# A change to a kernel

A Trainium2 kernel in raw Bass. Each change is traced through the code before it is run; then its result is given, and at the end why.

## The inputs

From the reference program:

~~~python
D_MODEL = 1024
BATCH = 1
SEQ = 256
DEPTH = 2
CONV_DIM = 512
CONV_WIDTH = 31
SB_HEADS = 8
SB_HEAD_DIM = 64
SB_DIM = SB_HEADS * SB_HEAD_DIM
SB_BLOCK = 128
GLA_HEADS = 4
GLA_DK = 128
GLA_DV = 128
GLA_KDIM = GLA_HEADS * GLA_DK
GLA_VDIM = GLA_HEADS * GLA_DV
GLA_GATE_RANK = 16
GLA_GATE_TAU = 16.0
GLA_CHUNK = 64
N_BRANCH = 3
IN_SIZES = (2 * CONV_DIM, 3 * SB_DIM, GLA_KDIM, GLA_KDIM, GLA_VDIM, GLA_VDIM, GLA_GATE_RANK, N_BRANCH * D_MODEL)
IN_COLS = 2 * CONV_DIM + 3 * SB_DIM + 2 * GLA_KDIM + 2 * GLA_VDIM + GLA_GATE_RANK + N_BRANCH * D_MODEL
D_FF = 2816
N_EXPERTS = 8
TOP_K = 2
D_FF_EXPERT = 3584
N_ADA = 6
EPS = 1e-6
kernel_name = 'hybrid_gated_conv_stickbreak_gla_moe'
_drawn_inputs = setup_inputs
def setup_inputs(seed: int = 0) -> dict:
    key = jax.random.key(seed)
    ks = iter(jax.random.split(key, 40))
    def nrm(shape, scale):
        return jax.random.normal(next(ks), shape, jnp.float32) * scale
    def gain(shape):
        return 1.0 + nrm(shape, 0.02)
    L = DEPTH
    ND = (DEPTH + 1) // 2
    NM = DEPTH // 2
    return {
        'x': nrm((BATCH, SEQ, D_MODEL), 1.0),
        'c': nrm((BATCH, D_MODEL), 1.0),
        'ada_w': nrm((L, D_MODEL, N_ADA * D_MODEL), 0.5 * D_MODEL ** -0.5),
        'ada_b': nrm((L, N_ADA * D_MODEL), 0.02),
        'mix_pre_g': gain((L, D_MODEL)),
        'mix_post_g': gain((L, D_MODEL)),
        'ffn_pre_g': gain((L, D_MODEL)),
        'ffn_post_g': gain((L, D_MODEL)),
        'w_in': nrm((L, D_MODEL, IN_COLS), D_MODEL ** -0.5),
        'gla_a2': nrm((L, GLA_GATE_RANK, GLA_KDIM), GLA_GATE_RANK ** -0.5),
        'gla_a_b': nrm((L, GLA_KDIM), 0.02),
        'conv_dw': nrm((L, CONV_WIDTH, CONV_DIM), CONV_WIDTH ** -0.5),
        'conv_dw_b': nrm((L, CONV_DIM), 0.02),
        'conv_ln_g': gain((L, CONV_DIM)),
        'conv_ln_b': nrm((L, CONV_DIM), 0.02),
        'gla_norm_g': gain((L, GLA_VDIM)),
        'w_conv_out': nrm((L, CONV_DIM, D_MODEL), CONV_DIM ** -0.5),
        'w_sb_out': nrm((L, SB_DIM, D_MODEL), SB_DIM ** -0.5),
        'w_gla_out': nrm((L, GLA_VDIM, D_MODEL), GLA_VDIM ** -0.5),
        'w_o': nrm((L, D_MODEL, D_MODEL), D_MODEL ** -0.5),
        'ffn_w_gate': nrm((ND, D_MODEL, D_FF), D_MODEL ** -0.5),
        'ffn_w_up': nrm((ND, D_MODEL, D_FF), D_MODEL ** -0.5),
        'ffn_w_down': nrm((ND, D_FF, D_MODEL), D_FF ** -0.5),
        'router_w': nrm((NM, D_MODEL, N_EXPERTS), D_MODEL ** -0.5),
        'moe_w_gate': nrm((NM, N_EXPERTS, D_MODEL, D_FF_EXPERT), D_MODEL ** -0.5),
        'moe_w_up': nrm((NM, N_EXPERTS, D_MODEL, D_FF_EXPERT), D_MODEL ** -0.5),
        'moe_w_down': nrm((NM, N_EXPERTS, D_FF_EXPERT, D_MODEL), D_FF_EXPERT ** -0.5),
    }
def setup_inputs(seed=0):
    import zlib
    import numpy as np
    out = dict(_drawn_inputs(seed))
    spreads = {}
    factors = {'mix_post_g': 2.83,
     'ffn_post_g': 4.062,
     'gla_a_b': 8.0,
     'conv_dw_b': 4.358,
     'conv_ln_g': 3.386,
     'gla_norm_g': 8.0}
    for name, (base, spread) in spreads.items():
        noise = np.random.default_rng([zlib.crc32(name.encode()), seed]).standard_normal(out[name].shape)
        drawn = base * np.exp(spread * noise) if base else spread * noise
        out[name] = __import__('jax').numpy.asarray(drawn.astype(out[name].dtype))
    for name, factor in factors.items():
        out[name] = (out[name] * factor).astype(out[name].dtype)
    return out
~~~

## The kernel

This version passes the check below. Parts that the changes do not touch are left out, as marked.

~~~python
from contextlib import ExitStack
import concourse.bass as bass
import numpy as np
from concourse import mybir
F32 = mybir.dt.float32
F32R = mybir.dt.float32r
BF16 = mybir.dt.bfloat16
I32 = mybir.dt.int32
U32 = mybir.dt.uint32
ALU = mybir.AluOpType
ACT = mybir.ActivationFunctionType
P = 128
D = 1024
T = 256
DEPTH = 2
KC = D // P
CONV = 512
TAPS = 31
SB_HEADS, SB_DH = 8, 64
GLA_HEADS, GLA_D = 4, 128
CH = 64
RANK = 16
D_FF = 2816
# ... lines 24 to 31 left out
LAG = 2
WBANKS = 3
# ... lines 34 to 37 left out
PAIRS = D_FF // 256
FIRST = 8
# ... lines 40 to 52 left out
def plan():
    units = []
    for k in range(KC):
        units += [("ada", 0, 0, k), ("zk", 0, k, 0)]
    for layer in range(DEPTH):
        later = [("ada", 0, 1, k) for k in range(KC)] + [("ada", 0, 2, k) for k in range(4)]
# ... lines 59 to 66 left out
        for q in range(4):
            units.append(("wo", layer, q, 0))
            if layer == 0 and q:
                units.append(later.pop(0))
        if layer == 0:
            later = [("ada", 0, 2, k) for k in range(4, KC)]
# ... lines 73 to 82 stand in the diff
    return units
def ada_groups(g, k):
# ... lines 85 to 89 left out
W_UNITS = [u for u in PLAN if u[0] != "ada"]
N_W = len(W_UNITS)
POS = {u: n for n, u in enumerate(PLAN)}
ADA_EARLY = [u for u in PLAN if u[0] == "ada" and POS[u] < POS["z", 0, 27, 0]]
# ... lines 94 to 102 stand in the diff
    for w, u in enumerate(W_UNITS):
        if u[0] == "zk" or u[0] == "z" and u[2] < 28:
            own = (0, 1, 2)
            if u[2] == 0:
                last[2] = w - 1
        elif u[0] in ("z", "out"):
            own = (0, 1)
        else:
            own = (0, 1, 3)
            if u[:1] + u[2:3] == ("wo", 0):
                last[3] = w - 1
        slot[u] = min(own, key=lambda i: last[i])
        freed[u] = last[slot[u]] + 1
        last[slot[u]] = w
    return slot, freed
SLOT, FREED = slots()
MOE_SLOTS = [SLOT[u] for u in W_UNITS[-3:]]
assert len(set(MOE_SLOTS)) == 3
VECS = {}
# ... lines 122 to 130 left out
A_H = A_X + 2048
A_GATES = A_H + 2048
A_Y = A_GATES + 6144
YW = TAPS - 1 + T
A_SQ = A_Y + 4 * YW
# ... lines 136 to 141 left out
A_ST = A_GG + 1024
# ... lines 143 to 146 left out
C_MOD = A_CONST + 4 * P
C_VEC = C_MOD + DEPTH * 80
C_DEC = C_VEC + N_VEC
C_EPS = C_DEC + 16
A_END = C_EPS + 8
def program(nc, x_t, vecs, c_row, glr_w, a2, router, stream, experts, out_t):
    with ExitStack() as ctx:
        def sb(name, shape, dt=F32):
            return ctx.enter_context(nc.sbuf_tensor(name, shape, dt))
        def sem(name):
            return ctx.enter_context(nc.semaphore(name))
        raw = sb("raw", [P, RAW, WORDS])
        w_hi2 = sb("w_hi", [P, SPLIT, WORDS], F32R)
        w_lo2 = sb("w_lo", [P, SPLIT, WORDS], F32R)
        ar = sb("arena", [P, A_END])
        acts = sb("acts", [P, 10240 + SHIFT], F32R)
        w_hi = [w_hi2[:, 0, :], w_hi2[:, 1, :], acts[:, 4096:6144], acts[:, 6144:8192]]
        w_lo = [w_lo2[:, 0, :], w_lo2[:, 1, :], acts[:, 8192:10240], acts[:, 8192:10240]]
# ... lines 165 to 170 left out
        bank = [ctx.enter_context(nc.psum_tensor(f"bank{i}", [P, 512], F32)) for i in range(8)]
        WB = bank[0:3]
        Z = bank[3:5]
        O = bank[5:7]
        M = bank[7]
        def area(at, *dims):
            n = int(np.prod(dims))
            v = ar[:, at:at + n]
            if len(dims) == 2:
                return v.rearrange("p (a b) -> p a b", a=dims[0])
            if len(dims) == 3:
                return v.rearrange("p (a b c) -> p a b c", a=dims[0], b=dims[1])
            return v
# ... lines 184 to 188 left out
        def f32(ap):
            return ap.bitcast(F32)
        x = area(A_X, KC, T)
        hf = area(A_H, KC, T)
# ... lines 193 to 196 left out
        squares = area(A_GATES + 2048, KC, T)
# ... lines 198 to 200 left out
        ypad = area(A_Y, 4, YW)
# ... lines 202 to 204 left out
        sig = [area(A_ST + 512 * i, 2, T) for i in range(2)]
# ... lines 206 to 210 left out
        gla_o, gla_sq = area(A_SK, 4, T), area(A_ST, 4, T)
        ident, ones = area(C_ID, P), area(C_ONES, P)
# ... lines 213 to 219 stand in the diff
        SH_M, SC_M, G_M, SH_F, SC_F, G_F, A_M, P_M, A_F, P_F = range(10)
        def vec(layer, name):
            at, n = VECS[name]
            at += C_VEC + V_LAYER * layer
            return ar[:, at:at + n]
        h_hi, h_lo = split_area(0, KC, T), split_area(2048, KC, T)
# ... lines 226 to 229 left out
        silu_g = [area(A_Y, 2, T), area(A_Y + 512, 2, T)]
        prod = [area(A_SQ, 2, T), area(A_SQ + 512, 2, T)]
        def bcast(row, n):
            return row.unsqueeze(1).to_broadcast([P, n, T])
# ... lines 234 to 241 left out
        both = area(A_GQ + 640, 2, 2, 8)
# ... lines 243 to 257 left out
        def flat(buffer):
            return buffer.rearrange("p a b -> p (a b)")[:, 0:384]
# ... lines 260 to 266 stand in the diff
        consumed = sem("unit_consumed")
        bank_read = [sem(f"bank_read_{i}") for i in range(8)]
# ... lines 269 to 272 left out
        consts, pad_zeroed = sem("constants_written"), sem("pad_zeroed")
        cond_loaded, cond_spread, cond_ready = sem("cond_loaded"), sem("cond_spread"), sem("cond_ready")
# ... lines 275 to 280 stand in the diff
        arg_ready, att_ready, o_ready = sem("stick_arg_ready"), sem("stick_att_ready"), sem("stick_o_ready")
        mask_written = sem("mask_written")
# ... lines 283 to 298 left out
        y_copied, x_updated = sem("y_copied"), sem("x_updated")
# ... lines 300 to 316 left out
        def mixer_units(layer):
            first = [("z", 0, u, 0) for u in range(FIRST if layer == 0 else 0)]
            return first + [u for u in W_UNITS if u[1] == layer and u[0] in ("z", "out", "wo")]
        def mixer_place(u):
            return mixer_units(u[1]).index(u)
        BANKS = {("z", 0, u, 0): [(u, 0)] for u in range(FIRST)}
# ... lines 323 to 334 left out
        FFN_UNITS = [u for u in W_UNITS if u[0] in ("gate", "up", "down")]
        def two(ap):
            return ap.rearrange("p (a b) -> p a b", a=2)
        def wait_done(eng, u):
            if u in WPOS:
                eng.wait_ge(consumed, WPOS[u] + 1)
            elif u[2] < FIRST - 1:
                eng.wait_ge(columns_done, u[2] + 1)
            else:
                eng.wait_ge(consumed, FIRST)
        def wait_read(eng, u):
            for b, before in BANKS[u]:
                eng.wait_ge(bank_read[b], before + 1)
        def moe_unit(step, k, rounds=0):
# ... lines 349 to 354 stand in the diff
            with eng.If(n > 0):
                with eng.Fori(0, n) as j:
                    expert = eng.value_load(ints[0:1, bass.ds(j + 1, 1)], min_val=0, max_val=N_EXP - 1)
                    body(j + N_EXP, expert)
                eng.nop()
            return n + N_EXP
        @block.sync
        def _(sp):
            def load(n, value, src):
                sp.wait_ge(raw_taken, value)
                sp.dma_start(raw[:, n % RAW, :], src).then_inc(loaded[n % RAW], 16)
# ... lines 366 to 451 left out
        def _(act):
            steps, norms = [0], [0]
            def link(ins):
                steps[0] += 1
                ins.then_inc(act_step, 1)
                act.wait_ge(act_step, steps[0])
            def write_hi(u):
                slot = POS[u] % RAW
                act.wait_ge(loaded[slot], 16 * (POS[u] // RAW + 1))
                if FREED[u]:
                    act.wait_ge(consumed, FREED[u])
                act.activation(w_hi[SLOT[u]], raw[:, slot, :], ACT.Copy).then_inc(hi_written, 1)
# ... lines 464 to 468 left out
            def norm(sums=M):
                norms[0] += 1
                act.wait_ge(norm_sum, norms[0])
                link(act.activation(rt, sums[:, 0:T], ACT.Ln, bias=eps, scale=1.0 / D))
                act.activation(rs, rt, ACT.Exp, scale=-0.5).then_inc(norm_root, 1)
            def square_x(updates):
                for q in range(4):
                    if updates:
                        act.wait_ge(x_updated, KC * (updates - 1) + 2 * q + 2)
                    else:
                        act.wait_ge(x_loaded[q // 2], 16)
                    act.activation(squares[:, 2 * q:2 * q + 2, :], x[:, 2 * q:2 * q + 2, :],
                                   ACT.Square).then_inc(norm_squares, 1)
# ... lines 482 to 498 stand in the diff
                    act.activation(h_hi[:, 2 * q:2 * q + 2, :], merged[:, 2 * q:2 * q + 2, :],
                                   ACT.Copy).then_inc(merged_hi, 1)
            def copy_unit(u, to, func=ACT.Copy, scale=1.0):
                wait_done(act, u)
                b = BANKS[u][0][0]
# ... lines 504 to 510 stand in the diff
                    to = sv[:, :, 256 * h:256 * h + 256] if part == 2 else (sq, sk)[part][:, 2 * h:2 * h + 2, :]
                    copy_unit(u, to, scale=SB_DH ** -0.5 if part == 0 else 1.0)
                elif u[0] == "z" and 10 <= i < Z_UNITS:
                    part, h = divmod(i - 10, 2)
                    to = gv[:, :, 256 * h:256 * h + 256] if part == 2 else \
                        (gq, gk, None, gg)[part][:, 2 * h:2 * h + 2, :]
                    copy_unit(u, to, scale=GLA_D ** -0.5 if part == 0 else 1.0)
                elif u[0] == "z" and i >= Z_UNITS:
                    j = i - Z_UNITS
                    if j == 10 and layer == 0:
                        act.wait_ge(raw_taken, POS[ADA_EARLY[-1]] + 1)
                        act.wait_ge(cond_ready, 2)
                    if j == 8:
                        act.wait_ge(la_ready, 2 * layer + 2)
                    copy_unit(u, gates[:, 2 * j:2 * j + 2, :])
                elif u[0] == "wo":
                    if i == 36:
                        act.wait_ge(s_split, 4 * (layer + 1))
                        root_ahead()
                    q = i - 36
                    act.wait_ge(consumed, WPOS[u] + 1)
                    act.activation(squares[:, 2 * q:2 * q + 2, :], two(bank[BANKS[u][0][0]]),
                                   ACT.Square).then_inc(norm_squares, 1)
                    copy_unit(u, y[:, 2 * q:2 * q + 2, :])
# ... lines 535 to 548 left out
            def log_a(layer, half):
# ... lines 550 to 552 left out
                for k in range(2):
                    h = 2 * half + k
                    act.activation(cum[:, h, :], M[:, T * k:T * k + T], ACT.Abs,
                                   bias=vec(layer, "gla_a_b")[:, h:h + 1]).then_inc(la_read, 1)
                    act.activation(gap[:, h, :], M[:, T * k:T * k + T], ACT.Relu,
                                   bias=neg_b[:, h:h + 1], scale=-1.0).then_inc(la_read, 1)
# ... lines 559 to 570 stand in the diff
                    stick_att(layer, i - 12)
                if 0 <= i - 11 < SB_HEADS:
# ... lines 573 to 575 left out
                if i == 21:
# ... lines 577 to 579 left out
                    act.activation(cum, cum, ACT.Ln, bias=1.0).then_inc(soft_ready, 1)
# ... lines 581 to 630 left out
            def dense_norm():
                root_ahead()
                for q in range(4):
                    if q < 3:
                        act.wait_ge(down_done, q + 1)
                    else:
                        act.wait_ge(consumed, WPOS[FFN_UNITS[-1]] + 1)
                    act.activation(squares[:, 2 * q:2 * q + 2, :], two(FB[q]),
                                   ACT.Square).then_inc(norm_squares, 1)
                norm()
            def mixer_norms(layer):
# ... lines 642 to 651 stand in the diff
                act.wait_ge(consumed, w - SPLIT)
                act.activation(expert_hi[s], raw[:, slot, :], ACT.Copy).then_inc(hi_written, 1)
            act.preload_act_table(ACT.Silu)
# ... lines 655 to 658 left out
            act.activation(cond[0][:, 512:D], bank[2][:, :], ACT.Silu).then_inc(cond_ready, 1)
# ... lines 660 to 667 left out
            for layer in range(DEPTH):
                units = mixer_units(layer)
                if layer == 0:
                    hook(layer, 1)
                    write_hi(units[FIRST])
                    for i in (0, 2, 4, 5, 6, 7):
                        evacuate(layer, i, units[i])
                        if i == 2:
                            hook(layer, 6)
                for i in range(0 if layer else FIRST, len(units)):
                    if i == LATE:
# ... lines 679 to 686 stand in the diff
                        hook(layer, i)
                    if layer == 0 and i == FIRST + 1:
# ... lines 689 to 701 stand in the diff
                        if i == 1:
                            mixer_norms(layer)
# ... lines 704 to 766 left out
        def _(dve):
            steps, norms = [0], [0]
            def link(ins):
                steps[0] += 1
                ins.then_inc(dve_step, 1)
                dve.wait_ge(dve_step, steps[0])
# ... lines 773 to 820 left out
            def split(hi, lo, src, done, value):
                link(dve.tensor_copy(hi, src))
                dve.tensor_tensor(lo, src, f32(hi), ALU.subtract).then_inc(done, 1)
# ... lines 824 to 827 left out
            def scale_chunk(layer, a, c):
                dve.scalar_tensor_tensor(hf[:, c, :], x[:, c, :], mod(layer, a)[:, c:c + 1], rs,
                                         ALU.mult, ALU.mult).then_inc(h_scaled, 1)
            def split_chunk(count, c):
# ... lines 832 to 865 stand in the diff
                for n in range(2):
                    for c in range(3):
                        first = (4, 4, 6)[c] if layer else FIRST + 1
                        k = TAPS * (i - first) // (26 - first) + n
# ... lines 870 to 872 left out
                        src, acc = ypad[:, c, k:k + T], conv_acc[:, c, :]
                        if k == 0:
                            ins = dve.tensor_scalar(acc, src, w, vec(layer, "conv_dw_b")[:, c:c + 1],
                                                    ALU.mult, ALU.add)
                        else:
                            dve.wait_ge(conv_taps, taps_done[c])
                            ins = dve.scalar_tensor_tensor(acc, src, w, acc, ALU.mult, ALU.add)
# ... lines 880 to 931 left out
            def merge(layer, i, u):
# ... lines 933 to 938 left out
                for j in range(2):
                    q = 2 * half + j
                    bk, before = BANKS[u][j]
                    g, m = gates[:, 8 * b + 2 * q:8 * b + 2 * q + 2, :], merged[:, 2 * q:2 * q + 2, :]
                    dve.tensor_tensor(m if b == 1 else g, two(bank[bk]), g, ALU.mult).then_inc(bank_read[bk], 1)
                    if b == 2:
                        dve.wait_ge(bank_read[bk], before + 1)
                        dve.wait_ge(branch_added, 4 * layer + q + 1)
                        dve.tensor_tensor(m, m, g, ALU.add).then_inc(merged_pair, 1)
            def hook(layer, i):
# ... lines 949 to 954 left out
                if i == 3:
# ... lines 956 to 962 stand in the diff
                if i == 26:
# ... lines 964 to 979 left out
                if i == 30:
                    dve.wait_ge(consumed, WPOS["z", layer, 27, 0] + 1)
# ... lines 982 to 987 left out
                if i in (35, 36):
                    for q in (2 * i - 70, 2 * i - 69):
                        dve.wait_ge(merged_hi, 4 * layer + q + 1)
                        dve.tensor_tensor(h_lo[:, 2 * q:2 * q + 2, :], merged[:, 2 * q:2 * q + 2, :],
                                          f32(h_hi[:, 2 * q:2 * q + 2, :]), ALU.subtract).then_inc(s_split, 1)
# ... lines 993 to 999 stand in the diff
                dve.tensor_tensor(expert_lo[s], raw[:, slot, :], f32(expert_hi[s]),
                                  ALU.subtract).then_inc(raw_taken, 1)
# ... lines 1002 to 1020 left out
            for layer in range(DEPTH):
                units = mixer_units(layer)
                if layer == 0:
                    take(units[FIRST])
                    for h in range(2):
# ... lines 1026 to 1037 stand in the diff
                    if i != LATE:
                        hook(layer, i)
                if layer == 0:
                    for i, u in enumerate(FFN_UNITS):
# ... lines 1042 to 1067 stand in the diff
                    moe_lo(0, 0)
# ... lines 1069 to 1075 stand in the diff
                    dve.tensor_scalar(to[:, P * t:P * t + P], iota, places_f[:, col], w[:, col],
                                      ALU.is_equal, ALU.mult).then_inc(ready, 1)
# ... lines 1078 to 1199 left out
        def _(pe):
            norms = [0]
            pe.wait_ge(consts, 5)
            def parts(slot, hi=w_hi, lo=w_lo):
                return ((hi[slot], True), (hi[slot], False), (lo[slot], True))
            def norm_sums(first=0, last=4, squares=squares, sums=M):
                for q in range(first, last):
                    pe.wait_ge(norm_squares, 4 * norms[0] + q + 1)
                    for c in (2 * q, 2 * q + 1):
                        mm = pe.matmul(sums[:, 0:T], ones, squares[:, c, :], start=(c == 0), stop=(c == KC - 1),
                                       skip_group_check=True)
                if last == 4:
                    mm.then_inc(norm_sum, 1)
                    norms[0] += 1
            def keep_warm(u, count):
                wait_read(pe, u)
                for _ in range(count):
                    pe.matmul(bank[BANKS[u][0][0]][:, :], ones, area(C_ID, 4 * P), start=True, stop=True)
            def begin(u):
                pe.wait_ge(raw_taken, POS[u] + 1)
                for b, before in BANKS[u]:
                    if before:
                        pe.wait_ge(bank_read[b], before)
                return SLOT[u]
            def project(u, hi, lo, ready=None, before=0, chunks=1):
                s = begin(u)
                out = two(bank[BANKS[u][0][0]])
                for k in range(KC):
                    if ready is not None:
                        pe.wait_ge(ready, before + k // chunks + 1)
                    for c in range(2):
                        for n, (w, high) in enumerate(parts(s)):
                            mm = pe.matmul(out[:, c, :], w[:, 256 * k + P * c:256 * k + P * c + P],
                                           (hi if high else lo)[:, k, :],
# ... lines 1234 to 1253 stand in the diff
                pe.wait_ge(hi_written, WPOS[u] + 1)
                pe.wait_ge(first_high, k + 1)
                for n, (w, h) in enumerate(((w_hi[s], h_hi), (w_lo[s], h_hi), (w_hi[s], h_lo))):
                    if n == 1:
                        pe.wait_ge(raw_taken, POS[u] + 1)
                    if n == 2:
                        pe.wait_ge(h_split, k + 1)
# ... lines 1261 to 1378 left out
            def gla_out(layer):
                pe.wait_ge(st_ready, layer + 1)
                pe.wait_ge(sc_masked, layer + 1)
                for h in range(GLA_HEADS):
# ... lines 1383 to 1387 left out
                    for j in range(1, 4):
                        mm = pe.matmul(out[:, CH * j:CH * j + CH], states[j - 1][:, P * h:P * h + P],
                                       e_in[:, h, CH * j:CH * j + CH], start=False, stop=(j == 3),
                                       skip_group_check=True)
# ... lines 1392 to 1398 left out
            def conv_sums(layer, src, ready, value, done):
                pe.wait_ge(ready, value)
                pe.wait_ge(pool_taps, TAPS * (layer + 1))
                for c in range(4):
# ... lines 1403 to 1409 stand in the diff
                if 0 <= i - 12 < SB_HEADS:
                    stick_o(layer, i - 12)
# ... lines 1412 to 1440 left out
            for _ in range(10):
                pe.matmul(bank[0][:, :], ones, area(C_ID, 4 * P), start=True, stop=True)
            pe.wait_ge(norm_root, 1)
            for k in range(KC):
                project_rows(k)
# ... lines 1446 to 1461 stand in the diff
                        b = u[2]
# ... lines 1463 to 1469 left out
                    elif u[2] == 0:
                        project(u, h_hi, h_lo, s_split, 4 * layer, 2)
                    else:
                        project(u, h_hi, h_lo)
                    hook(layer, i)
# ... lines 1475 to 1490 stand in the diff
                pe.wait_ge(h_ready, 3 * KC + k + 1)
                for t in range(2):
                    mm = pe.matmul(Z[0][:, 8 * t:8 * t + 8], hf[:, k, P * t:P * t + P], router_sb[:, k, :],
                                   start=(k == 0 and t == 0), stop=(k == KC - 1), skip_group_check=True)
# ... lines 1495 to 1614 left out
    for layer in range(DEPTH):
# ... lines 1616 to 1626 left out
    for n, (kind, layer, a, b) in enumerate(PLAN):
# ... lines 1628 to 1653 left out
        units = []
# ... lines 1655 to 1685 left out
~~~

## The check

Each version is built for the chip and then run in the instruction-level simulator with its race detector on. The run must end, and the outputs must be finite and agree with the reference within bounds. A version can fail by a data race, a semaphore race, a deadlock, NaN or inf, wrong values, a read of memory that it has not written, or a refusal by the build. The simulator fills memory that was never written with NaN and refuses most reads of bytes that still belong to an earlier tile.

## Change 1, to the kernel above

~~~diff
--- before.py
+++ after.py
@@ -73,10 +73,9 @@
             later += [("ada", 1, g, k) for g in range(3) for k in range(KC)]
             for t in range(PAIRS + 1):
                 if t < PAIRS:
-                    between = later[:1] if t else []
-                    later = later[len(between):]
-                    units += [("gate", 0, t, 0)] + between + [("up", 0, t, 0)] + later[:1]
-                    later = later[1:]
+                    n = 1 if t > 1 else 0
+                    units += [("gate", 0, t, 0)] + later[:n] + [("up", 0, t, 0)] + later[n:2 * n]
+                    later = later[2 * n:]
                 if t:
                     units += [("down", 0, t - 1, 0)] + later[:1]
                     later = later[1:]
@@ -94,9 +93,9 @@
 WPOS = {u: n for n, u in enumerate(W_UNITS)}
 LATE = 36
 MERGES = {m + 1: m for m in range(30, 36)}
-def ahead(i, n):
-    if i < 3:
-        return [i]
+def ahead(layer, i, n):
+    if layer and i < 3:
+        return ([0, 1], [2], [])[i]
     return [j for j in ((i, i + 1) if i == 3 else (i + 1,)) if j < n]
 def slots():
     slot, freed, last = {}, {}, [-1] * 4
@@ -213,7 +212,8 @@
         l_neg, neg = area(C_LNEG, P), area(C_NEG, P)
         rs, rt = area(C_RS, T), area(C_RT, T)
         decay = area(C_DEC, 4, 4)
-        eps = area(C_EPS, 8)[:, 0:1]
+        eps, shifted = area(C_EPS, 8)[:, 0:1], area(C_EPS + 4, 4)
+        shift_parts = sb("shift_parts", [P, KC, 2], F32R)
         def mod(layer, i):
             at = C_MOD + 80 * layer + 8 * i
             return ar[:, at:at + 8]
@@ -260,7 +260,7 @@
         SCATTER = (bank[2], bank[3], bank[7], bank[4])
         FB = Z + O
         TURNS = (0, 2, 1, 3)
-        ADA_TURN = (5, 7, 10)
+        ADA_TURN = (6, 9)
         loaded = [sem(f"unit_loaded_{i}") for i in range(RAW)]
         hi_written = sem("hi_written")
         raw_taken = sem("raw_unit_taken")
@@ -275,6 +275,9 @@
         dve_step, act_step, pool_step = sem("dve_step"), sem("act_step"), sem("pool_step")
         norm_squares, norm_sum, norm_root = sem("norm_squares"), sem("norm_sum"), sem("norm_root")
         h_scaled, h_ready, h_split = sem("h_scaled"), sem("h_ready"), sem("h_split")
+        shift_split, shift_done = sem("shift_split"), sem("shift_products_done")
+        early_high, early_split, early_read = sem("early_high"), sem("early_split"), sem("early_chunk_read")
+        first_gate = sem("first_gate_ready")
         first_high = sem("first_h_high")
         lr_ready, lr_copied = sem("low_rank_ready"), sem("low_rank_copied")
         z_ready, ln_ready, sp_ready = sem("stick_z_ready"), sem("stick_ln_ready"), sem("stick_sp_ready")
@@ -349,6 +352,12 @@
             n, w = N_UNITS + k, N_W + k
             landed = step * (16 * EU // RAW) + rounds * 16 + 16 * (n // RAW + 1)
             return n % RAW, landed, MOE_SLOTS[k % 3], step * EU + rounds * RAW + w
+        EARLY = (FFN_UNITS[0:2], mixer_units(1)[0:2])
+        def wait_early(eng, n, c):
+            if c < KC - 1:
+                eng.wait_ge(early_read, (KC - 1) * n + c + 1)
+            else:
+                eng.wait_ge(consumed, WPOS[EARLY[n][1]] + 1)
         def over_steps(eng, body):
             eng.wait_ge(list_ready, 1)
             n = eng.value_load(ints[0:1, 0:1], min_val=0, max_val=3)
@@ -482,17 +491,31 @@
             def norm_x(updates):
                 square_x(updates)
                 norm()
-            def shift(layer, b, count, split_too=True):
+            def high_ahead_of_root(layer, a, n, updates, u):
                 for c in range(KC):
-                    shift_chunk(layer, b, count, c, split_too)
-            def shift_chunk(layer, b, count, c, split_too=True):
+                    act.wait_ge(x_updated, KC * (updates - 1) + c + 1)
+                    act.activation(h_hi[:, c, :], x[:, c, :], ACT.Identity,
+                                   scale=mod(layer, a)[:, c:c + 1]).then_inc(early_high, 1)
+                    if c % 2:
+                        act.activation(squares[:, c - 1:c + 1, :], x[:, c - 1:c + 1, :],
+                                       ACT.Square).then_inc(norm_squares, 1)
+                    if c == 3:
+                        write_hi(u)
+                norm()
+            def shift_chunk(layer, b, count, c, high=True, keep=True):
                 act.wait_ge(h_scaled, KC * (count - 1) + c + 1)
                 bias = mod(layer, b)[:, c:c + 1]
-                if split_too:
+                if high:
                     ins = act.activation(h_hi[:, c, :], hf[:, c, :], ACT.Identity, bias=bias)
                     if count == 1:
                         ins.then_inc(first_high, 1)
-                act.activation(hf[:, c, :], hf[:, c, :], ACT.Identity, bias=bias).then_inc(h_ready, 1)
+                if keep:
+                    ins = act.activation(hf[:, c, :], hf[:, c, :], ACT.Identity, bias=bias)
+                ins.then_inc(h_ready, 1)
+            def finish_gate(u, to, func, n):
+                wait_read(act, u)
+                for c in range(2):
+                    act.activation(to[:, c, :], to[:, c, :], func, bias=shifted[:, c:c + 1]).then_inc(first_gate, 1)
             def merged_high(layer, half):
                 for q in (2 * half, 2 * half + 1):
                     act.wait_ge(merged_pair, 4 * layer + q + 1)
@@ -504,7 +527,9 @@
                 act.activation(to, two(bank[b]), func, scale=scale).then_inc(bank_read[b], 1)
             neg_b = area(C_DEC, 16)[:, 0:4]
             def evacuate(layer, i, u):
-                if u[0] == "z" and i in (0, 2):
+                if u[0] == "z" and i == 0 and layer:
+                    finish_gate(u, sig[0], ACT.Sigmoid, 1)
+                elif u[0] == "z" and i in (0, 2):
                     copy_unit(u, sig[i // 2], ACT.Sigmoid)
                 elif u[0] == "z" and 4 <= i < 10:
                     part, h = divmod(i - 4, 2)
@@ -559,12 +584,14 @@
             def hook(layer, i):
                 if i == 1:
                     if layer:
-                        norm_x(2 * layer)
-                        shift(layer, SH_M, 2 * layer + 1)
+                        high_ahead_of_root(layer, A_M, 1, 2 * layer, ("z", layer, 2, 0))
+                        for c in range(KC):
+                            wait_early(act, 1, c)
+                            shift_chunk(layer, SH_M, 2 * layer + 1, c)
                     act.activation(neg_b, vec(layer, "gla_a_b"), ACT.Copy, scale=-1.0).then_inc(lr_copied, 1)
                 if i == 6:
                     act.preload_act_table_set("natural_log_exp_and_others")
-                if i == 2:
+                if i == (3 if layer else 2):
                     act.wait_ge(lr_ready, layer + 1)
                     act.activation(glr[0:RANK, :], M[0:RANK, 0:T], ACT.Copy).then_inc(lr_copied, 1)
                 if 0 <= i - 12 < SB_HEADS:
@@ -642,10 +669,16 @@
                 norm()
                 if layer:
                     moe_hi(0, 2)
-                else:
-                    write_hi(FFN_UNITS[1])
-                norm_x(2 * layer + 1)
-                shift(layer, SH_F, 2 * layer + 2, split_too=(layer == 0))
+                    norm_x(2 * layer + 1)
+                    for c in range(KC):
+                        shift_chunk(layer, SH_F, 2 * layer + 2, c, high=False)
+                    return
+                high_ahead_of_root(layer, A_F, 0, 1, FFN_UNITS[2])
+                for c in range(KC):
+                    wait_early(act, 0, c)
+                    shift_chunk(layer, SH_F, 2, c, keep=False)
+                    if c == 4:
+                        write_hi(FFN_UNITS[3])
             def moe_hi(step, k, rounds=0):
                 slot, landed, s, w = moe_unit(step, k, rounds)
                 act.wait_ge(loaded[slot], landed)
@@ -679,8 +712,9 @@
                         hook(layer, i)
                     if layer and i == 1:
                         dense_norm()
-                    for j in ahead(i, len(units)):
-                        write_hi(units[j])
+                    for j in ahead(layer, i, len(units)):
+                        if i != 1:
+                            write_hi(units[j])
                     if i - LAG >= (0 if layer else FIRST):
                         evacuate(layer, i - LAG, units[i - LAG])
                     if i != LATE:
@@ -689,13 +723,17 @@
                         hook(layer, 2)
                 if layer == 0:
                     for i, u in enumerate(FFN_UNITS):
-                        if i < LAG:
-                            evacuate(layer, 38 + i, units[38 + i])
-                        if i != 1:
+                        if i == 0:
+                            evacuate(layer, 38, units[38])
+                        if i < 2 or i > 3:
                             write_hi(u)
+                        if i == 1:
+                            evacuate(layer, 39, units[39])
                         if i >= LAG:
                             b = FFN_UNITS[i - LAG]
-                            if b[0] == "gate":
+                            if i == LAG:
+                                finish_gate(b, silu_g[0], ACT.Silu, 0)
+                            elif b[0] == "gate":
                                 if b[2] >= 2:
                                     act.wait_ge(ff_split, b[2] - 1)
                                 copy_unit(b, silu_g[b[2] % 2], ACT.Silu)
@@ -832,34 +870,71 @@
                 dve.wait_ge(h_ready, KC * (count - 1) + c + 1)
                 dve.tensor_tensor(h_lo[:, c, :], hf[:, c, :], f32(h_hi[:, c, :]),
                                   ALU.subtract).then_inc(h_split, 1)
-            def norm_in(layer, a, count, split_too=True):
+            def split_shifted(layer, b, count, c):
+                dve.wait_ge(h_ready, KC * (count - 1) + c + 1)
+                dve.scalar_tensor_tensor(h_lo[:, c, :], hf[:, c, :], mod(layer, b)[:, c:c + 1], f32(h_hi[:, c, :]),
+                                         ALU.add, ALU.subtract).then_inc(h_split, 1)
+            def norm_in(layer, a, count):
                 inverse_root()
                 for c in range(KC + 2):
                     if c < KC:
                         scale_chunk(layer, a, c)
-                    if c >= 2 and split_too:
+                    if c >= 2 and a == A_M:
+                        wait_early(dve, 1, c - 2)
                         split_chunk(count, c - 2)
-            def norm_out(src, layer, p, count, banks=None):
+                    elif c >= 2 and layer == 0:
+                        wait_early(dve, 0, c - 2)
+                        split_shifted(layer, SH_F, count, c - 2)
+            def norm_out(src, layer, p, count, banks=None, early=None):
                 inverse_root()
-                for c in range(KC + 1):
+                for c in range(KC + 2 if early else KC + 1):
                     if c < KC:
                         steps[0] += 1
                         of = two(banks[c // 2])[:, c % 2, :] if banks else src[:, c, :]
                         dve.scalar_tensor_tensor(src[:, c, :], of, mod(layer, p)[:, c:c + 1], rs,
                                                  ALU.mult, ALU.mult).then_inc(dve_step, 1)
-                    if c:
+                    if 0 < c <= KC:
                         dve.wait_ge(dve_step, steps[0] - (c < KC))
                         dve.tensor_tensor(x[:, c - 1, :], x[:, c - 1, :], src[:, c - 1, :],
                                           ALU.add).then_inc(x_updated, 1)
+                    if early and c >= 2:
+                        n, factor = early
+                        dve.wait_ge(early_high, KC * n + c - 1)
+                        dve.scalar_tensor_tensor(h_lo[:, c - 2, :], x[:, c - 2, :], factor[:, c - 2:c - 1],
+                                                 f32(h_hi[:, c - 2, :]), ALU.mult,
+                                                 ALU.subtract).then_inc(early_split, 1)
                 dve.wait_ge(x_updated, KC * count)
+            def split_shift(layer, b):
+                link(dve.tensor_copy(shift_parts[:, :, 0], mod(layer, b)))
+                dve.tensor_tensor(shift_parts[:, :, 1], mod(layer, b), f32(shift_parts[:, :, 0]),
+                                  ALU.subtract).then_inc(shift_split, 1)
+            def scale_first(n, u, to):
+                dve.wait_ge(shift_done, n + 1)
+                link(dve.reduce_sum(shifted, M[:, T:T + 8].rearrange("p (a b) -> p a b", b=2),
+                                    mybir.AxisListType.X))
+                scale_unit(u, to)
+            def scale_unit(u, to):
+                wait_done(dve, u)
+                b, before = BANKS[u][0]
+                dve.tensor_tensor(to, two(bank[b]), bcast(rs, 2), ALU.mult).then_inc(bank_read[b], 1)
+                dve.wait_ge(bank_read[b], before + 1)
+            def gate_first(n, to, gate):
+                dve.wait_ge(first_gate, 2 * n + 2)
+                for c in range(2):
+                    link(dve.scalar_tensor_tensor(to[:, c, :], to[:, c, :], shifted[:, 2 + c:3 + c], gate[:, c, :],
+                                                  ALU.add, ALU.mult))
             def glu(layer, h):
                 u = ("z", layer, 2 * h + 1, 0)
+                to = ypad[:, 2 * h:2 * h + 2, TAPS - 1:YW]
+                dve.wait_ge(pad_zeroed, layer + 1)
+                if layer and h == 0:
+                    scale_unit(u, to)
+                    gate_first(1, to, sig[0])
+                    return
                 wait_read(dve, ("z", layer, 2 * h, 0))
                 wait_done(dve, u)
-                dve.wait_ge(pad_zeroed, layer + 1)
                 b, before = BANKS[u][0]
-                dve.tensor_tensor(ypad[:, 2 * h:2 * h + 2, TAPS - 1:YW], two(bank[b]), sig[h],
-                                  ALU.mult).then_inc(bank_read[b], 1)
+                dve.tensor_tensor(to, two(bank[b]), sig[h], ALU.mult).then_inc(bank_read[b], 1)
                 dve.wait_ge(bank_read[b], before + 1)
             taps_done = {}
             def taps(layer, i):
@@ -956,7 +1031,9 @@
                     glu(layer, 0)
                 if i == 5:
                     glu(layer, 1)
-                if i == FIRST + 1:
+                if layer and i == 2:
+                    scale_first(1, ("z", layer, 0, 0), sig[0])
+                if i == (4 if layer else FIRST + 1):
                     dve.wait_ge(lr_ready, layer + 1)
                 if (4 if layer else FIRST + 1) <= i < 26:
                     taps(layer, i)
@@ -993,7 +1070,7 @@
             def mixer_out(layer):
                 for j in range(4):
                     wait_read(dve, ("wo", layer, j, 0))
-                norm_out(y, layer, P_M, 2 * layer + 1)
+                norm_out(y, layer, P_M, 2 * layer + 1, early=None if layer else (0, mod(0, A_F)))
             def moe_lo(step, k, rounds=0):
                 slot, _, s, w = moe_unit(step, k, rounds)
                 dve.wait_ge(hi_written, w + 1)
@@ -1026,12 +1103,14 @@
                         glu(layer, h)
                 for i in range(0 if layer else FIRST, len(units)):
                     if i == 1 and layer:
-                        norm_out(y, 0, P_F, 2 * layer, FB)
+                        norm_out(y, 0, P_F, 2 * layer, FB, early=(1, mod(1, A_M)))
+                    if i == 0:
+                        split_shift(layer, SH_M)
                     if i == LATE:
                         merge(layer, MERGES[i], units[MERGES[i]])
                     if i == LATE:
                         hook(layer, i)
-                    for j in ahead(i, len(units)):
+                    for j in ahead(layer, i, len(units)):
                         take(units[j])
                     if i != LATE and i in MERGES:
                         merge(layer, MERGES[i], units[MERGES[i]])
@@ -1042,26 +1121,33 @@
                         if i == 1:
                             finish_mixer_out(0)
                             finish_ffn_in(0)
-                            mixer_out(layer)
+                            split_shift(layer, SH_F)
                         take(u)
                         if i == 1:
+                            mixer_out(layer)
+                        if i == 2:
                             norm_in(layer, A_F, 2 * layer + 2)
+                            scale_first(0, FFN_UNITS[0], silu_g[0])
                         if i >= LAG and FFN_UNITS[i - LAG][0] == "up":
                             b = FFN_UNITS[i - LAG]
                             t = b[2]
-                            wait_read(dve, ("gate", 0, t, 0))
-                            dve.wait_ge(consumed, WPOS[b] + 1)
-                            bk, before = BANKS[b][0]
-                            dve.tensor_tensor(prod[t % 2], two(bank[bk]), silu_g[t % 2],
-                                              ALU.mult).then_inc(bank_read[bk], 1)
-                            dve.wait_ge(bank_read[bk], before + 1)
+                            if t == 0:
+                                scale_unit(b, prod[0])
+                                gate_first(0, prod[0], silu_g[0])
+                            else:
+                                wait_read(dve, ("gate", 0, t, 0))
+                                dve.wait_ge(consumed, WPOS[b] + 1)
+                                bk, before = BANKS[b][0]
+                                dve.tensor_tensor(prod[t % 2], two(bank[bk]), silu_g[t % 2],
+                                                  ALU.mult).then_inc(bank_read[bk], 1)
+                                dve.wait_ge(bank_read[bk], before + 1)
                             split(ff_hi[t % 2], ff_lo[t % 2], prod[t % 2], ff_split, t + 1)
                         if u == ("up", 0, ADA_TURN[0], 0):
                             finish_ffn_out(0)
                             finish_mixer_in(1, None)
                         if u == ("up", 0, ADA_TURN[1], 0):
                             finish_mixer_out(1)
-                        if u == ("up", 0, ADA_TURN[2], 0):
+                        if u == ("down", 0, PAIRS - 1, 0):
                             finish_ffn_in(1)
                             finish_ffn_out(1)
                 else:
@@ -1069,7 +1155,7 @@
                     moe_lo(0, 1)
                     mixer_out(layer)
                     moe_lo(0, 2)
-                    norm_in(layer, A_F, 2 * layer + 2, split_too=False)
+                    norm_in(layer, A_F, 2 * layer + 2)
             def select(column, to, w, ready):
                 for t in range(2):
                     col = bass.ds(column + 16 * t, 1)
@@ -1234,20 +1320,39 @@
                                            start=(k == 0 and n == 0 and c == 0),
                                            stop=(k == KC - 1 and n == 2), skip_group_check=True)
                 mm.then_inc(consumed, 1)
-            def project_pair(units, before):
-                at = [begin(u) for u in units]
+            def shift_products(n):
+                pe.wait_ge(shift_split, n + 1)
+                for j, u in enumerate(EARLY[n]):
+                    s = begin(u)
+                    for c in range(2):
+                        at = T + 4 * j + 2 * c
+                        for k in range(KC):
+                            for m, w in enumerate((w_hi[s], w_lo[s])):
+                                mm = pe.matmul(M[:, at:at + 2], w[:, 256 * k + P * c:256 * k + P * c + P],
+                                               shift_parts[:, k, :], start=(j == 0 and c == 0 and k == 0 and m == 0),
+                                               stop=(k == KC - 1 and m == 1), skip_group_check=True)
+                mm.then_inc(shift_done, 1)
+            def project_early(n):
                 for k in range(KC):
-                    pe.wait_ge(h_split, before + k + 1)
-                    for s, u in zip(at, units):
-                        out = two(bank[BANKS[u][0][0]])
-                        for c in range(2):
-                            for n, (w, high) in enumerate(parts(s)):
-                                mm = pe.matmul(out[:, c, :], w[:, 256 * k + P * c:256 * k + P * c + P],
-                                               (h_hi if high else h_lo)[:, k, :],
-                                               start=(k == 0 and n == 0 and c == 0),
-                                               stop=(k == KC - 1 and n == 2), skip_group_check=True)
-                        if k == KC - 1:
-                            mm.then_inc(consumed, 1)
+                    for m in range(3):
+                        if m == 0:
+                            pe.wait_ge(early_high, KC * n + k + 1)
+                        if m == 2:
+                            pe.wait_ge(early_split, KC * n + k + 1)
+                        for u in EARLY[n]:
+                            s = SLOT[u]
+                            w, h = ((w_hi[s], h_hi), (w_lo[s], h_hi), (w_hi[s], h_lo))[m]
+                            out = two(bank[BANKS[u][0][0]])
+                            for c in range(2):
+                                mm = pe.matmul(out[:, c, :], w[:, 256 * k + P * c:256 * k + P * c + P], h[:, k, :],
+                                               start=(k == 0 and m == 0 and c == 0),
+                                               stop=(k == KC - 1 and m == 2), skip_group_check=True)
+                            if k == KC - 1 and m == 2:
+                                mm.then_inc(consumed, 1)
+                    if k < KC - 1:
+                        mm.then_inc(early_read, 1)
+                    if k in (1, 2, 3, 4):
+                        norm_sums(k - 1, k)
             def project_rows(k):
                 u = ("zk", 0, k, 0)
                 s = SLOT[u]
@@ -1403,7 +1508,7 @@
                     mm = pe.matmul(Z[1][:, 0:T], ones, src[:, c, :], start=(c == 0), stop=(c == 3))
                 mm.then_inc(done, 1)
             def hook(layer, i):
-                if i == (0 if layer else FIRST):
+                if i == (2 if layer else FIRST):
                     if layer == 0:
                         wait_read(pe, ("z", layer, 7, 0))
                     low_rank(layer)
@@ -1446,16 +1551,16 @@
             for layer in range(DEPTH):
                 if layer:
                     norm_sums(1, 4)
-                    keep_warm(("gate", 0, PAIRS - 1, 0), 3)
-                    norm_sums()
-                    keep_warm(("gate", 0, PAIRS - 1, 0), 2)
+                    shift_products(1)
                 for i, u in enumerate(mixer_units(layer)):
                     if layer == 0 and i < FIRST:
                         continue
                     if i == 0:
-                        project_pair(mixer_units(layer)[0:2], 2 * layer * KC)
+                        project_early(1)
                     elif i == 1:
                         pass
+                    elif i == 2 and layer:
+                        project(u, h_hi, h_lo, h_split, 2 * KC)
                     elif u[0] == "z":
                         (project_tokens if z_columns()[u[2]][1] else project)(u, h_hi, h_lo)
                     elif u[0] == "out":
@@ -1475,16 +1580,20 @@
                     if i == 38:
                         norm_sums(0, 2)
                 norm_sums(2, 4)
-                keep_warm(("wo", layer, 2, 0), 3)
-                norm_sums()
-                keep_warm(("wo", layer, 2, 0), 2)
-                if layer == 0:
+                if layer:
+                    keep_warm(("wo", layer, 2, 0), 3)
+                    norm_sums()
+                    keep_warm(("wo", layer, 2, 0), 2)
+                else:
+                    shift_products(0)
                     for i, u in enumerate(FFN_UNITS):
                         if u[0] == "down":
                             project_down(u)
                         elif i == 0:
-                            project_pair(FFN_UNITS[0:2], KC)
-                        elif i > 1:
+                            project_early(0)
+                        elif i == 2:
+                            project(u, h_hi, h_lo, h_split, KC)
+                        elif i > 2:
                             project(u, h_hi, h_lo)
             pe.wait_ge(router_loaded, 16)
             for k in range(KC):
~~~

### Trace

1. The hunks in order.
   - `plan()`: no `ada` units for t = 0 and 1 except one after `down 0`.
   - `ahead` takes a layer; layer 1 gives [0,1], [2], [].
   - New buffers: `shifted` (four words at C_EPS+4) and `shift_parts` (F32R, 64 bytes per partition).
   - `ADA_TURN` becomes (6, 9).
   - Seven semaphores are added.
   - `EARLY` and `wait_early` are added.
   - ACT: `high_ahead_of_root`, `shift_chunk`, `finish_gate`, and a moved hook and `write_hi` calls.
   - DVE: `split_shifted`, an early part in `norm_out`, `split_shift`, `scale_first`, `scale_unit`, `gate_first`, `glu`.
   - PE: `shift_products` into bank 7 columns 256 to 263, `project_early`, low rank moved to i = 2, and two `keep_warm`/`norm_sums` runs replaced.

2. Do the `ada` units arrive in time? PAIRS = 11. The list holds 4 + 24 = 28. After t = 1 one unit is placed, and t = 2..10 place three each, giving 28 before `down 10`. Before `up 6` there are 1 + 12 + 1 = 14, and 4 + 8 = 12 are needed. Before `up 9` there are 1 + 21 + 1 = 23 for 20. The final finish at `("down", 0, PAIRS - 1, 0)` sees all 28. The grouping inside `ada_groups` is left out; the counts fit.

3. New space. `shifted` spans C_EPS+4..C_EPS+7, and `A_END = C_EPS + 8`, so it is inside the arena. `reduce_sum` writes all four words before any bias read. `shift_parts` is written by `split_shift` before PE passes `shift_split >= n + 1`. Its second write follows `shift_done >= 1`, waited in `scale_first(0)`. No new word is read unwritten.

4. Arithmetic. The early chunk is x·A, split as `h_hi` and x·A − `h_hi`. The bank then holds W·(xA), and `scale_unit` multiplies by `rs`. The products give W·shift in pairs over (hi, lo), with `w_hi` and `w_lo` both accumulated. Column 4j + 2c reduces to index 2j + c. `finish_gate` uses 0 and 1, and `gate_first` uses 2 and 3. In layer 0 `hf` stays unshifted and `split_shifted` adds the shift, so `h_lo` is right. Values agree.

5. Could ACT and DVE deadlock on the early part of layer 0?
   - DVE adds x chunk 0 and ACT passes `x_updated >= 1`, giving `early_high` 1. DVE at c = 2 waits `KC * n + c - 1` = 1, which is met. At c = 9 it waits 8, supplied after `x_updated` 8.
   - ACT at c = 3 calls `write_hi(FFN_UNITS[2])`, gate 1. With slots 0, 1 and 3 rotating, it is freed by `wo` 3, already issued ahead on PE.
   - PE at k = 4 runs `norm_sums(3, 4)`, so ACT `norm()` completes.
   - `write_hi(FFN_UNITS[3])` needs gate 0 consumed. PE reaches that with `early_split` 8, which DVE gives in `norm_out`, independent of ACT's shift.
   The cycle does not exist.

6. Layer 1: z 0 and z 1 are written at i = 0 and z 2 at c = 3. Slot 2 has `last[2] = w - 1`, so z 2 waits for `down 10`, which is consumed by then. `x_updated` targets are 8 + c + 1, and `early_high` runs from 9. DVE takes z 2 after `norm_out`, in unit order. ACT at i = 2 waits for the z 0 read; DVE supplies it from `scale_first` in hook 2. No stall.

7. Overwriting early `h_hi` and `h_lo`: `early_read` is attached to the last m = 2 matmul of chunks 0..6, seven per pass, matching `(KC - 1) * n + c + 1`. Chunk 7 waits for both units consumed. The Trainium skill (the TensorE page) says matmuls complete in program order, so this covers m = 0 and m = 1 too. The DVE read of `h_hi` precedes `early_split`, on which PE waited. Closed.

8. `rs` reuse: `norm()` rewrites `rs` only after the c = 7 wait on `x_updated`, and all eight DVE scalings by the old `rs` precede that addition. Closed. `bank_read` counts: the z 0 and gate 0 reads move from ACT to DVE, still one increment each.

9. Bank 7 (`M`) between `norm_sums` and `shift_products`. In layer 0 PE issues `norm_sums(2, 4)`, whose last matmul increments `norm_sum`, then `shift_products(0)`. ACT, on that increment, runs `act.activation(rt, sums[:, 0:T], ACT.Ln, ...)` from `M`. Does PE wait for that read?
   - `pe.wait_ge(shift_split, n + 1)` is met by DVE's `split_shift`, before `mixer_out`.
   - `begin(u)` waits on `raw_taken` for gate 0 and up 0, taken before `mixer_out`, and on `bank_read` of their output banks. The printed lines inside `begin` concern those banks, not M.
   - No wait uses `norm_root` or `act_step`.
   So the 64 matmuls writing `M[:, at:at + 2]` may run while ACT reads columns 0..255 of the same bank, across all four quadrants. The removed sequence had `keep_warm` on another bank, then `norm_sums()`, whose `norm_squares` waits came after `x_updated` and hence after the Ln read.

10. Is disjointness of columns enough? The Trainium skill (the PSUM page) says a TensorE write and a ScalarE read of one bank × quadrant at once raise `PSUM_COLLISION`, also at disjoint columns, and that readers mostly get wrong data. Here both start from the same event, the end of the norm sums. Layer 1 repeats it: `norm_sums(1, 4)` then `shift_products(1)`, with `shift_split` 2 given at i = 0 before `norm_out`. The bytes themselves do not overlap. The `start` of the first product clears only written-bits, and the finished sums keep their data, so stored values would be right apart from the collision.

11. Does a later `norm_sums` spoil the products? In `project_early` its first matmul clears bits but leaves columns 256..263 intact, and it comes after the Ln read through `x_updated` and `norm_squares`. DVE's `reduce_sum` follows `norm_in`, hence `norm_root`, so it does not meet those sums.

12. A second place: PE's layer 1 low rank at i = 2 writes `M[0:RANK, 0:T]` after z 2, which needs only `h_split` 24. DVE's `reduce_sum` on `M[:, T:T + 8]` comes after those splits. The body of `low_rank` is left out, so its waits cannot be judged. `log_a` is ordered: ACT's `glr` copy comes after `finish_gate`, which follows the DVE read.

13. Weighing. Formulas, counts and early overwrites close. The open fault is the unordered TensorE write and ScalarE read of bank 7 in step 9, met first in layer 0 and repeated in layer 1. A byte-only comparison would not see it; a bank-wise one would. The forecast is a PSUM bank conflict, with real doubt left by the disjoint columns.

Verdict before the run: it fails with a data race (chance of passing: 45 in 100).

### Result

The version failed with a data race.

~~~text
PsumBankConflict: PSUM bank conflict (core 0): Activation READ(bank7) and the earlier PE WRITE(bank7) both use PSUM bank 7, partitions 0-31, and nothing orders them: the earlier instruction is PE instruction #2102 and engine Activation is only synchronized with PE instructions through #2082.
Prior Instruction I-6972 :  PE Matmult out=[dt.float32@bank7_set+258:[[512, 128], [1, 2]]] in=[dt.float32r@shift_parts_set+2:[[16, 128], [1, 2]], dt.float32r@w_lo_set+384:[[4096, 128], [1, 128]]] start_tensor_calc=False stop_tensor_calc=False tile_size=(128, 128) tile_position=(0, 0) 
Current Instruction I-1100 : ACT Activation wait:S[norm_sum]>=2 out=[dt.float32@arena_set+20344:[[21744, 128], [1, 256]]] in=[dt.float32@bank7_set:[[512, 128], [1, 256]], dt.float32@arena_set+21736:[[21744, 128], [1, 1]], 0.0009765625, 0] func=ActivationFunctionType.Ln  update:S[act_step]++1
~~~

## Trying a fix

Step 9 found it: the ACT `Ln` on `norm_sum` 2 reads bank 7 while PE #2102, the `w_lo` product at `bank7` column 258, is unordered. `norm_root` closes it in both layers; step 12's `reduce_sum` against `low_rank` likely needs z 0's `bank_read`.

~~~diff
--- before.py
+++ after.py
@@ -1323,4 +1323,5 @@
             def shift_products(n):
                 pe.wait_ge(shift_split, n + 1)
+                pe.wait_ge(norm_root, norms[0])
                 for j, u in enumerate(EARLY[n]):
                     s = begin(u)
@@ -1510,6 +1511,5 @@
             def hook(layer, i):
                 if i == (2 if layer else FIRST):
-                    if layer == 0:
-                        wait_read(pe, ("z", layer, 7, 0))
+                    wait_read(pe, ("z", layer, 0 if layer else 7, 0))
                     low_rank(layer)
                 if 0 <= i - 12 < SB_HEADS:
~~~

`norm_root` rises after the linked `Ln`, so the products follow that read; ACT reaches it without any product. In layer 1 `scale_unit` raises z 0's `bank_read` after the linked `reduce_sum`, and DVE needs nothing that PE issues after z 2. Neither wait closes a cycle. The count relies on `norm_root` rising once per norm, which left-out lines could break. Another fault hidden behind the first conflict remains the larger risk. Chance of passing: 72 in 100.

The patched version deadlocked.

~~~text
DeadlockException: Deadlock detected!
simulate(): machine quiescent with 64 timeline(s) still parked — deadlock:
  core 0 I-12373: parked on SemWait { wait: SyncWait { sync_type: semaphore, id: 107, ant_name: Some("raw_unit_taken"), wait_mode: sem_ge_reg, wait_value: None, wait_reg: Some("SP_tmp_89") }, receive_overhead_ns: 0 }
  core 0 I-1281: parked on SemWait { wait: SyncWait { sync_type: semaphore, id: 108, ant_name: Some("unit_consumed"), wait_mode: sem_ge_imm, wait_value: Some(73), wait_reg: None }, receive_overhead_ns: 8 }
  core 0 I-1282: parked on DeviceAcquire { device: Engine { engine: Activation, component: WAIT_STAGE }, role: OTHER, parts: DeviceParts { mask: 65535, mode: 0 } }
  core 0 I-1284: parked on DeviceAcquire { device: Engine { engine: Activation, component: WAIT_STAGE }, role: OTHER, parts: DeviceParts { mask: 65535, mode: 0 } }
[cut]
~~~

### A second try, on top of the first

The conflict of the first try no longer shows; that run stops in a deadlock which the early race report hid. ACT I-1281 waits for `unit_consumed` 73. The FFN units hold positions 40 to 72, so 73 means `down` 10. z 1 of layer 1 has position 74 and slot 1, last held by `down` 10, so its `FREED` is 73. `ahead(1, 0, n)` now gives [0, 1], which puts that `write_hi` before `dense_norm`. PE's layer 1 code begins with `norm_sums(1, 4)`, so `norm_sums(0, 1)` likely stands inside the left-out `project_down`, before its increment, and waits for the squares of `dense_norm`. ACT and PE then wait for each other. The repair can write z 1's high part after `dense_norm` and before z 2; DVE's order of takes can stay.

~~~diff
--- before.py
+++ after.py
@@ -713,6 +713,7 @@
                     if layer and i == 1:
                         dense_norm()
+                        write_hi(units[1])
                     for j in ahead(layer, i, len(units)):
-                        if i != 1:
+                        if i > 1 or j == 0:
                             write_hi(units[j])
                     if i - LAG >= (0 if layer else FIRST):
~~~

ACT now supplies all four pairs of squares before it needs count 73. The order of `hi_written` stays z 0, z 1, z 2. DVE waits in its take of z 1 until `dense_norm` ends, but that norm needs only ACT and PE, and `shift_products(1)` still gets both units. Layer 0 is untouched. The remaining risk is a fault in the layer 1 early part, which no run has shown to complete, or a left-out dependence. Chance of passing: 77 in 100.

The patched version passed the check.

The pass confirms the patched version in the simulator; it was not run on a chip. The patch cures both faults, but `norm_root` orders the products behind the `Exp` too, more than the `Ln` read needs, and gives up that overlap; z 1's early write is undone. The `low_rank` wait, a guess at left-out lines, was not tested alone. The place of `norm_sums(0, 1)` is also a guess. The count 73 in the printed deadlock message does not by itself tell z 1's wait for 73 from the fourth wait of `dense_norm`, which is for 73 too; the pass after moving z 1's write speaks for the former. "ACT now supplies all four pairs of squares before it needs count 73" is false: `dense_norm` waits for 73 before the fourth pair.

## Why change 1 failed

For the race, the rule comes from the result and the Trainium skill (the PSUM page): accesses by two engines to one bank and quadrant need an order, even at disjoint columns. Formerly `keep_warm` used another bank, and the next `norm_sums()` waited on squares of the updated x, after the read. A chip would be harmed if the accesses overlap: the page gives `PSUM_COLLISION` and mostly wrong reads.

For the deadlock, an engine that waits for a slot to be freed must first have issued whatever the slot's last user needs from that engine to finish. Before the change `ahead` gave [0] at i = 0 and [1] at i = 1, so z 1's write followed `dense_norm`. Inside `dense_norm` the first three pairs of squares wait on `down_done`, and the fourth alone waits on the full count of `consumed`. A PE sum over an early pair can thus run before `down` 10 is counted. That it does so before that increment rests on left-out lines, though the pass after moving the one `write_hi` agrees with it.

The trace in hindsight. The forecast was right about the first message. Step 9 decided it, and step 10 supplied the disjoint-column rule. The first result settles the doubt in step 13 about disjoint columns: the checker works by bank. Step 1 is false in one count: "Seven semaphores are added"; the diff adds six (`shift_split`, `shift_done`, `early_high`, `early_split`, `early_read`, `first_gate`).

Step 6 is false in "No stall". It placed z 0 and z 1 at i = 0 and gave the wait for `down` 10 to z 2, at c = 3, but z 1 carries the same wait in slot 1, where ACT has not yet run `dense_norm`. Step 5 looked for such a cycle in layer 0 only, and step 13 therefore named the bank conflict as the one open fault.

Step 12 rests on the left-out body of `low_rank`; the patched version adds a wait there, and no run shows whether it was needed. Step 2's grouping, and the link from `norm_in` to `norm_root` in step 11, rest on left-out lines.

To carry over. When new matmuls go into spare columns of a PSUM bank that another engine still reads, look for a PE wait that follows that read. Disjoint columns and a semaphore that only announces the earlier sums do not order it. When a slot's write moves earlier, check for each unit moved that the engine which writes it has already issued what the slot's last user needs from that engine.
